# A change to a kernel

A Trainium2 kernel in raw Bass. Each change is traced through the code before it is run; then its result is given, and at the end why.

## The inputs

From the reference program:

~~~python
D_MODEL = 1024
BATCH = 1
SEQ = 512
DEPTH = 1
DEC_BATCH = 8
DEC_SEQ = 1
PAST_LEN = 2048
PAGE_SIZE = 128
D_MIX = 2 * D_MODEL
D_ATTN = D_MIX // 2
D_SSM = D_MIX - D_ATTN
MLA_HEADS = 8
QK_NOPE = 128
QK_ROPE = 64
V_HEAD = D_ATTN // MLA_HEADS
Q_RANK = 384
KV_RANK = 256
ROPE_THETA = 10000.0
SOFTMAX_SCALE = (QK_NOPE + QK_ROPE) ** -0.5
SSD_HEADDIM = 64
SSD_HEADS = D_SSM // SSD_HEADDIM
SSD_GROUPS = 2
HEADS_PER_GROUP = SSD_HEADS // SSD_GROUPS
D_STATE = 128
CONV_W = 4
CONV_DIM = D_SSM + 2 * SSD_GROUPS * D_STATE
CHUNK = 128
Q_BLOCK = 128
EPS = 1e-6
NEG_BIG = -1e30
SPLIT_POINTS = (Q_RANK,
                Q_RANK + KV_RANK,
                Q_RANK + KV_RANK + QK_ROPE,
                Q_RANK + KV_RANK + QK_ROPE + D_ATTN,
                Q_RANK + KV_RANK + QK_ROPE + D_ATTN + D_SSM,
                Q_RANK + KV_RANK + QK_ROPE + D_ATTN + D_SSM + CONV_DIM)
D_IN_PROJ = SPLIT_POINTS[-1] + SSD_HEADS
kernel_name = 'hymba_mla_ssd_decode_step'
~~~

The reference program's inputs, by name, type and shape:

~~~text
x_prompt: float32 [1, 512, 1024]
x_sample: float32 [8, 1, 1024]
cache_ckv: float32 [1, 160, 128, 256]
cache_krope: float32 [1, 160, 128, 64]
state_conv: float32 [1, 8, 3, 1536]
state_ssm: float32 [1, 8, 16, 64, 128]
page_table: int32 [8, 16]
norm_pre: float32 [1, 1024]
w_in: float32 [1, 1024, 4304]
q_a_norm: float32 [1, 384]
w_q_b: float32 [1, 384, 1536]
kv_a_norm: float32 [1, 256]
w_uk: float32 [1, 256, 8, 128]
w_uv: float32 [1, 256, 8, 128]
conv_w: float32 [1, 4, 1536]
conv_b: float32 [1, 1536]
dt_bias: float32 [1, 16]
a_log: float32 [1, 16]
d_skip: float32 [1, 16]
ssm_norm: float32 [1, 1024]
w_out: float32 [1, 2048, 1024]
norm_post: float32 [1, 1024]
~~~

## The kernel

This version passes the check below. Parts that the changes do not touch are left out, as marked.

~~~python
import concourse.bass as bass
from concourse import mybir
from contextlib import ExitStack
F = mybir.dt.float32
R = mybir.dt.float32r
I32 = mybir.dt.int32
ALU = mybir.AluOpType
ACT = mybir.ActivationFunctionType
AX = mybir.AxisListType
P = 128
D = 1024
NT, NB = 512, 8
TT = NT + NB
# ... lines 14 to 16 left out
QR, KVR = 384, 256
SH, HD, GR, NS = 16, 64, 2, 128
CH, NCH = 128, 4
XT = 12
# ... lines 21 to 26 left out
TILES = ([("qa", k) for k in range(3)] + [("c", k) for k in range(2)] + [("kd", 0)]
         + [("z", k) for k in range(4)] + [("x", k) for k in range(XT)] + [("z", k) for k in range(4, 16)])
ITEMS = ([("in", j) for j in range(10)] + [("qb", j) for j in range(6)] + [("in", j) for j in range(10, 34)]
         + [("out", h, m, k, 1 - k if h == 0 else k) for h in range(2) for m in range(8) for k in range(2)])
NIN = 40
# ... lines 32 to 34 left out
    _u += {"in": 2, "qb": 4, "out": _it[3] if _it[0] == "out" else 0}[_it[0]]
UNIT0.append(_u)
# ... lines 37 to 42 stand in the diff
M_ID, M_ONE, M_TRI, M_MQ, M_ML = range(5)
T_E0, T_E1, T_RQ, T_RK = range(4)
NORM_TILES = [8, 3, 2, 4, 4, 16]
NORM_WIDTH = [D, QR, KVR, 512, 512, D]
# ... lines 47 to 54 left out
RING = [("k", 0), ("k", 1)]
for _h in range(H):
# ... lines 57 to 63 stand in the diff
SSM_HIGH = {5: (0, 1), 6: (2, 3), 7: (4, 5, 6, 7)}
SSM_LOW = {5: (0, 1), 6: (2, 3), 7: (4, 5), 8: (6, 7)}
(X_KR, X_DT, X_AC, X_ACT, X_CK, X_RQ, X_QL, X_SELF) = (1, 2, 3, 4, 5, 6, 10, 11)
ZT = {}
XI = {}
for _i, _it in enumerate(ITEMS[:NIN]):
    if _it[0] == "in" and TILES[_it[1]][0] in "zx":
        (ZT if TILES[_it[1]][0] == "z" else XI)[TILES[_it[1]][1]] = _i
TB = TT * 4
A_, B_, C_, D_, K_ = 0, 16 * TB, 32 * TB, 44 * TB, 56 * TB
F_ = K_ + 4 * TB
G_ = F_ + 24576
H_ = G_ + 36864
def build(nc, a):
    ctx = ExitStack()
    BASE = (nc.sbuf_base + 63) // 64 * 64
    def at(name, shape, dt, off):
        return nc.alloc_sbuf_tensor_at(name, shape, dt, offset=BASE + off).ap()
    def sem(name):
        return ctx.enter_context(nc.semaphore(name))
    xw_hi = at("xw_hi", [P, KD, TT], R, A_)
# ... lines 85 to 92 stand in the diff
    sinT = at("sinT", [P, TT], F, B_ + 5 * TB)
    r_q = at("r_q", [P, TT], F, B_ + 6 * TB)
    r_kv = at("r_kv", [P, TT], F, B_ + 7 * TB)
    rot = at("rot", [P, 4, P], F, B_ + 8 * TB)
    dtw = at("dtw", [P, 6, 80], F, B_ + 9 * TB)
    sel = at("sel", [NB, GR, P], F, B_ + 10 * TB)
    cktok = at("cktok", [NB, KVR], F, B_ + 10 * TB + 1024)
    acT = at("acT", [64, P], F, B_ + 11 * TB)
    dsT = at("dsT", [32, NB], F, B_ + 11 * TB + 512)
    dsample = at("dsample", [NB, 32], F, B_ + 11 * TB + 544)
    aexp = at("aexp", [P, SH], F, B_ + 11 * TB + 704)
    w_ukT = at("w_ukT", [P, H, KVR], F, B_ + 12 * TB)
    xbc = at("xbc", [P, XT, TT], F, C_)
# ... lines 106 to 121 left out
    w_raw += [at(f"w_raw{s}", [P, 1024], F, G_ + 16384 + 4096 * (s - 2)) for s in (2, 3)]
    w_hi += [at(f"w_hi{s}", [P, 1024], R, G_ + 24576 + 4096 * (s - 2)) for s in (2, 3)]
    w_lo += [at("w_lo2", [P, 1024], R, G_ + 32768), at("w_lo3", [P, 1024], R, C_ + 10 * TB)]
    v = at("v", [P, NCH, H * VH], F, F_)
    pt = at("pt", [P, 1280], F, F_ + 16384)
    ea = at("ea", [P, 2, NT - CH], F, F_ + 21504)
    page = at("page", [P, 4, 4, 576], F, G_)
    dec = ([at(f"dec{k}", [P, NT], F, G_ + 24576 + 2048 * k) for k in range(4)]
# ... lines 130 to 136 stand in the diff
    w_uv = [at(f"w_uv{s}", [P, 2, 512], F, G_ + 4096 * s) for s in range(2)]
    w_uk = at("w_uk", [P, 2, 2, NOPE], F, G_ + 14336)
    xres_g = at("xres_g", [P, 7, TT], F, G_)
    r_pre = at("r_pre", [P, TT], F, H_)
    xres_u = at("xres_u", [P, TT], F, H_ + TB)
    u = [at("u0", [P, TT], F, H_ + TB), at("u1", [P, TT], F, H_ + 2 * TB)]
    sq = [at("sq0", [P, TT], F, H_ + 3 * TB), at("sq1", [P, TT], F, H_ + 4 * TB)]
    xdte = [at("xdte0", [P, 512], F, H_ + 3 * TB), at("xdte1", [P, 512], F, H_ + 4 * TB)]
    sqs = at("sqs", [P, TT], F, H_ + 5 * TB)
# ... lines 146 to 150 left out
    for name, shape in (("cm", [P, 5, P]), ("cols", [P, NCOL]), ("rows", [P, 2, SH]), ("qlp", [P, 2, NB, 32]),
# ... lines 152 to 161 left out
        if name == "qlp":
            dxs = at("dxs", [P, 2, 8, NB], F, o)
# ... lines 164 to 170 left out
        if name == "qru":
            ys = at("ys", [P, 8, NB], F, o)
# ... lines 173 to 180 left out
    cm, cols, rows, qlp, qrl, qru = (small[k] for k in ("cm", "cols", "rows", "qlp", "qrl", "qru"))
# ... lines 182 to 188 left out
    px = ctx.enter_context(nc.psum_tensor("px", [P, 4, 512], F))
    ac_dram = nc.dram_tensor("ac_dram", [NCH, SH, CH], F, kind="Internal").ap()
    ds_dram = nc.dram_tensor("ds_dram", [2, SH, NB], F, kind="Internal").ap()
    bc_dram = nc.dram_tensor("bc_dram", [4 * NB, NS], F, kind="Internal").ap()
# ... lines 193 to 199 left out
    s_acd, s_dsd, s_bcd = sem("acum_in_dram"), sem("dts_in_dram"), sem("bc_in_dram")
    s_dx, s_sts = sem("dx_loaded"), sem("conv_state_loaded")
    s_ea, s_bcs = [sem(f"ea_loaded{s}") for s in range(2)], [sem(f"bcs_loaded{s}") for s in range(2)]
# ... lines 203 to 209 stand in the diff
    s_kv = [sem(f"w_uv_loaded{s}") for s in range(2)]
    a_xhi, a_whi, a_sq, a_rt = sem("xw_hi_done"), sem("w_hi_done"), sem("squares_done"), sem("roots_done")
    a_qhi, a_dt, a_silu, a_tap = sem("qn_hi_done"), sem("dt_exp_done"), sem("silu_done"), sem("conv_tap_done")
    a_prob, a_ptb, a_zs = sem("sample_prob_done"), sem("ptb_copied"), sem("z_silu_done")
    a_cvs, a_bct, a_cp, a_dx = sem("conv_sample_silu"), sem("bc_t_copied"), sem("b_cb_copied"), sem("dx_exp_done")
    a_ea, a_dec, a_h, a_mhi = sem("ea_done"), sem("decay_done"), sem("state_decayed"), sem("mix_hi_done")
# ... lines 216 to 219 left out
    v_order, v_aux, v_qa, v_qlo, v_ck = sem("vector_order"), sem("aux_read"), sem("qa_scaled"), sem("qn_lo_done"), sem("ckv_done")
    v_rq, v_dt, v_conv, v_smx, v_ol = (sem("q_rope_done"), sem("dt_steps"), sem("conv_done"), sem("sample_max_done"),
                                       sem("o_lat_read"))
    v_cs, v_xdt, v_st, v_dm, v_y = sem("conv_sample_done"), sem("xdt_done"), sem("states_done"), sem("decay_cb_done"), sem("y_done")
    v_dot = sem("sample_dots_done")
    a_shi, v_h, v_dx = sem("ssm_hi_done"), sem("sample_states_done"), sem("sample_dx_done")
# ... lines 226 to 232 stand in the diff
    v_scaled, g_scaled, g_fin = sem("out_scaled"), sem("last_out_scaled"), sem("last_out_done")
    p_tot, g_xe, v_gs, v_sn = sem("group_total"), sem("x_to_end_done"), sem("sample_gated"), sem("sample_normed")
    g_sqg, v_gm = sem("group_squares_added"), sem("ssm_normed")
    p_x, p_b, p_cb, p_st, p_y = sem("xs_transposed"), sem("b_transposed"), sem("cb_full"), sem("state_full"), sem("y_full")
    p_bct, p_v, p_os, p_ring = sem("bc_transposed"), sem("v_full"), sem("o_sample_full"), sem("ring_full")
# ... lines 238 to 240 left out
    halves = [slice(0, HALF), slice(HALF, TT)]
# ... lines 242 to 263 left out
    def _(sp):
        def load_item(i):
# ... lines 266 to 276 left out
            elif it[0] == "qb":
# ... lines 278 to 283 stand in the diff
                sp.wait_ge(p_pn, n - 3)
# ... lines 285 to 293 left out
        sp.dma_start(cm, a["cm"]).then_inc(s_const, 16)
# ... lines 295 to 300 left out
        for i in range(NIN):
# ... lines 302 to 305 left out
            if i == 15:
                sp.wait_ge(v_dt, 5)
# ... lines 308 to 323 stand in the diff
            sp.dma_start(dec[h % 6].rearrange("p (c l) -> p c l", c=NCH),
                         ac_dram[:, h, :].partition_broadcast(P)).then_inc(s_acb[h % 6], 16)
        def load_ea(t):
            if t >= 2:
                sp.wait_ge(v_y, t - 1)
            for hh in range(2):
                sp.dma_start(ea[64 * hh:64 * hh + 64, t % 2, :].rearrange("p (c l) -> p c l", c=NCH - 1),
                             ac_dram[1:NCH, 2 * t + hh, :].partition_broadcast(64)).then_inc(s_ea[t % 2], 16)
        def load_uk(h):
# ... lines 333 to 349 stand in the diff
            sp.dma_start(w_uv[k], a["w_uv"][k]).then_inc(s_kv[k], 16)
# ... lines 351 to 359 left out
        sp.wait_ge(v_ev, NIN_UNITS)
# ... lines 361 to 368 stand in the diff
        sp.wait_ge(v_aux, X_CK)
# ... lines 370 to 389 stand in the diff
            load_ea(t + 2)
            if t % 2 and t < 4:
                load_uk(4 + t // 2)
        load_ea(7)
# ... lines 394 to 413 stand in the diff
        sp.dma_start(xres_g, a["xT"][:, 0:7]).then_inc(s_xr, 16)
        for i in range(NIN + 4, NIN + 18):
            load_item(i)
            if i in (NIN + 4, NIN + 8):
                load_bcs(6 + (i - NIN - 4) // 4)
        sp.wait_ge(v_mlo, 16)
        sp.dma_start(xres_u, a["xT"][:, 7]).then_inc(s_xr, 16)
# ... lines 421 to 427 stand in the diff
            else:
# ... lines 429 to 434 left out
        for n, (m0, m1) in enumerate(LAST):
            sp.wait_ge(v_fin, SHARE + n + 1)
# ... lines 437 to 443 stand in the diff
        def hi(i):
# ... lines 445 to 456 left out
            act.activation(w_hi[s][:, 0:n], w_raw[s][:, 0:n], ACT.Copy).then_inc(a_whi, 1)
        def square(inst, j, src):
# ... lines 459 to 462 left out
            if inst in (3, 4):
                t = n - SQ0[3]
                act.wait_ge(p_st, 2 * NCH)
# ... lines 466 to 481 left out
        def out_root(h):
            act.wait_ge(p_ss, 7 + h)
            act.activation(r_pre[:, halves[h]], px[:, h, 0:HALF], ACT.Sqrt, bias=epsc, scale=1.0 / D).then_inc(a_rt, 1)
# ... lines 485 to 493 left out
        def tap(t):
            act.wait_ge(v_ev, UNIT0[XI[t]] + 2)
            if t >= 2:
                act.wait_ge(a_silu, t - 1)
            act.activation(u[t % 2][:, 0:NT], xbc[:, t, 0:NT], ACT.Copy, scale=col(C_CW + 4 * t + 3)).then_inc(a_tap, 1)
        def silu_x(t):
            act.wait_ge(v_conv, t + 1)
            act.wait_ge(g_last, t + 1)
            act.activation(xbc[:, t, 0:NT], u[t % 2][:, 0:NT], ACT.Silu, bias=col(C_CB + t)).then_inc(a_silu, 1)
# ... lines 503 to 512 stand in the diff
            act.wait_ge(v_smx, n + 1)
            act.activation(alpha[:, n:n + 1], nmh[:, g, p:p + 1], ACT.Exp, bias=nmh[:, g, p + 1:p + 2], scale=-1.0)\
# ... lines 515 to 517 left out
            act.activation(psm[:, n % 2, :], px[:, n % 2, 0:P], ACT.Exp, bias=nmh[:, g, p + 1:p + 2],
# ... lines 519 to 522 left out
        def x_high(k):
            act.wait_ge(s_x[k // 2], 16)
            act.activation(xw_hi[:, k, :], xraw[:, k, :], ACT.Copy, scale=col(C_PRE + k)).then_inc(a_xhi, 1)
        def first_hi(i):
            act.wait_ge(s_wl[i], 16)
            for part in range(2):
                c = slice(512 * part, 512 * part + 512)
                act.activation(w_hi[i][:, c], w_raw[i][:, c], ACT.Copy).then_inc(a_whi, 1)
# ... lines 531 to 542 left out
        for i in range(NIN):
# ... lines 544 to 560 left out
            if i == 6:
                root(2, r_kv)
                for k in range(3):
                    act.wait_ge(v_qa, k + 1)
                    act.activation(qn_hi[:, k, :], first[:, k, :], ACT.Copy, scale=col(C_QA + k)).then_inc(a_qhi, 1)
            if i == 10:
                act.wait_ge(v_dt, 1)
                act.activation(dtw[:, 3, :], dtw[:, 2, :], ACT.Exp).then_inc(a_dt, 1)
                act.wait_ge(s_rows, 16)
                act.activation(aexp, rows[:, 1, :], ACT.Exp).then_inc(a_dt, 1)
            if i == 11:
                act.wait_ge(s_const, 16)
                act.activation(mask_r, cm[:, M_MQ, :], ACT.Copy).then_inc(a_mask, 1)
                act.wait_ge(a_mask, 1)
                act.activation(ident_r, cm[:, M_ID, :], ACT.Copy).then_inc(a_mask, 1)
            if i == 12:
                act.wait_ge(v_dt, 4)
                act.activation(dtw[:, 3, 0:64], dtw[:, 1, 0:64], ACT.Exp).then_inc(a_dt, 1)
                act.activation(ealast, dtw[:, 2, 0:64], ACT.Exp).then_inc(a_dt, 1)
# ... lines 580 to 582 left out
            for t in range(1, XT + 2, 2):
# ... lines 584 to 587 left out
                if i == XI[1] + t + 1:
                    for k in (t - 1, t):
                        if k < XT:
                            tap(k)
# ... lines 592 to 602 stand in the diff
            for c in range(NCH):
                x = dec[h % 6][:, CH * c:CH * c + CH]
                last = act.activation(x, x, ACT.Relu, bias=acum[:, SH * c + h:SH * c + h + 1], scale=-1.0)
# ... lines 606 to 616 stand in the diff
        def exp_ea(t):
            act.wait_ge(s_ea[t % 2], 32 * (t // 2 + 1))
            act.activation(ea[:, t % 2, :], ea[:, t % 2, :], ACT.Exp).then_inc(a_ea, 1)
        def copy_v(n):
            act.wait_ge(p_v, n + 1)
            act.activation(v[:, n % 4, 512 * (n // 4):512 * (n // 4) + 512], pm[:, 2 + n % 2, :], ACT.Copy).then_inc(a_v, 1)
        def copy_k(h):
# ... lines 624 to 626 left out
            act.activation(kn[:, h % 2, :], pm[:, bank(("k", h)), :], ACT.Copy).then_inc(a_ring, 1)
# ... lines 628 to 641 left out
        def mix_high(h):
            act.wait_ge(v_mix, h + 1)
            act.activation(mix_hi[:, h, 0:NT], u[h % 2][:, 0:NT], ACT.Copy).then_inc(a_mhi, 1)
        def ssm_high(t):
            act.wait_ge(v_gm, t + 1)
            act.activation(mix_hi[:, 8 + t, 0:NT], xbc[:, t, 0:NT], ACT.Copy).then_inc(a_shi, 1)
        for k in range(2):
            act.wait_ge(p_b, k + 1)
            act.activation(btok[:, 2 * k:2 * k + 2], px[:, k, :].rearrange("p (c g n) -> p c g n", c=2, g=2), ACT.Copy)\
               .then_inc(a_cp, 1)
        for t in range(12, 16):
            silu_z(t)
        for n in range(8):
# ... lines 655 to 666 stand in the diff
        copy_k(1)
        for s in range(-1, H):
# ... lines 669 to 676 left out
            if s < 0:
                act.wait_ge(v_zs, 1)
                act.activation(mix_hi[:, 0:H, NT:TT], zs, ACT.Copy).then_inc(a_zh, 1)
# ... lines 680 to 689 left out
                decays(4 * s + 3)
            copy_pt(s, 2)
# ... lines 692 to 698 stand in the diff
                exp_ea(2 * s + 1)
            if 1 <= s <= 2:
# ... lines 701 to 709 left out
        hi(NIN + 2)
        for i in range(NIN, len(ITEMS)):
# ... lines 712 to 718 stand in the diff
            if i == NIN + NOUT - 1:
                act.wait_ge(p_tot, 1)
                act.activation(r_pre[:, 0:GR * NB], px[:, 0, 0:GR * NB], ACT.Sqrt, bias=epsc, scale=1.0 / 512).then_inc(a_rt, 1)
                act.wait_ge(v_sn, 1)
                act.activation(mix_hi[:, 8:16, NT:TT], gs, ACT.Copy).then_inc(a_mhi, 1)
# ... lines 724 to 727 left out
    def _(dve):
        order = [0]
        def link(ins):
            order[0] += 1
            ins.then_inc(v_order, 1)
            dve.wait_ge(v_order, order[0])
        def lo(i):
            s, n = slot(i), 768 if ITEMS[i][0] == "qb" else 1024
            dve.wait_ge(a_whi, i + 3)
            dve.tensor_tensor(w_lo[s][:, 0:n], w_raw[s][:, 0:n], w_hi[s][:, 0:n].bitcast(F), ALU.subtract)\
# ... lines 738 to 743 stand in the diff
                    do(n)
# ... lines 745 to 768 left out
        def rope_k():
# ... lines 770 to 776 left out
            last.then_inc(v_aux, 1)
            dve.wait_ge(v_aux, X_KR)
            link(dve.tensor_tensor(krz[0][0:64, :], sq[0][0:64, :], sq[1][0:64, :], ALU.add))
            link(dve.tensor_tensor(krz[1][64:128, :], sq[0][64:128, :], sq[1][64:128, :], ALU.add))
        def rope_q(r):
# ... lines 782 to 786 left out
            last.then_inc(v_aux, 1)
            dve.wait_ge(v_aux, X_RQ + r)
            link(dve.tensor_tensor(q[:, 8 + r, :], q[:, 8 + r, :], cosT, ALU.mult))
            dve.tensor_tensor(q[:, 8 + r, :], q[:, 8 + r, :], sq[0], ALU.add).then_inc(v_rq, 1)
# ... lines 791 to 821 left out
        def sample_out_t(g):
            dve.wait_ge(p_pv, g + 1)
            dve.tensor_copy(olT[:, :, g, :], px[:, 2, KVR:2 * KVR].rearrange("p (r n) -> p r n", r=2)).then_inc(v_ol, 1)
        taps = cols[:, C_CW:C_CW + 4 * XT].rearrange("p (t k) -> p t k", k=4)
        new = [P, XT, NB]
        def sample_conv():
            dve.wait_ge(s_sts, 16)
            dve.wait_ge(a_rt, 6)
            link(dve.tensor_tensor(cvs[:, 0], xbc[:, :, NT:TT], taps[:, :, 3:4].to_broadcast(new), ALU.mult))
            for k in range(3):
                link(dve.tensor_tensor(cvs[:, 1], stS[:, :, k, :], taps[:, :, k:k + 1].to_broadcast(new), ALU.mult))
# ... lines 833 to 838 stand in the diff
            dve.scalar_tensor_tensor(xw_lo[:, k, :], xraw[:, k, :], col(C_PRE + k), xw_hi[:, k, :].bitcast(F),
                                     ALU.mult, ALU.subtract).then_inc(v_xlo, 1)
        def first_lo(i):
            for part in range(2):
                c = slice(512 * part, 512 * part + 512)
# ... lines 844 to 862 left out
        for i in range(NIN):
# ... lines 864 to 889 left out
            if i == 10:
# ... lines 891 to 896 left out
                dve.tensor_tensor(dtw[0:NB, 0, 64:80], px[0:NB, 0, 64:80], rows[0:NB, 0, :], ALU.add).then_inc(v_aux, 1)
                dve.wait_ge(v_aux, X_DT)
                link(dve.tensor_scalar(dtw[:, 1, :], dtw[:, 0, :], 0.0, None, ALU.max))
                dve.scalar_tensor_tensor(dtw[:, 2, :], dtw[:, 0, :], -1.0, dtw[:, 0, :], ALU.mult, ALU.min).then_inc(v_dt, 1)
            if i == 11:
# ... lines 902 to 913 left out
                dve.scalar_tensor_tensor(da, dtt.rearrange("p (c h) -> p c h", c=5), -1.0,
                                         aexp.unsqueeze(1).to_broadcast([P, 5, SH]), ALU.mult, ALU.mult).then_inc(v_dt, 1)
                dve.wait_ge(v_dt, 2)
            if i == 12:
# ... lines 918 to 921 left out
                dve.tensor_copy(dtw[:, 2, 0:64], px[:, 1, 64:128]).then_inc(v_aux, 1)
                link(dve.tensor_copy(dsample[:, 0:SH], dtt[0:NB, 64:80]))
                dve.wait_ge(v_aux, X_AC)
                dve.tensor_copy(dsample[:, SH:2 * SH], dtw[0:NB, 5, 64:80]).then_inc(v_dt, 1)
            if i == 13:
# ... lines 927 to 931 left out
                dve.tensor_copy(cktok, px[0:NB, 3, 0:KVR]).then_inc(v_aux, 1)
            if i == 14:
                dve.wait_ge(p_aux, X_CK)
                link(dve.tensor_copy(sq[1][:, 0:2 * KVR], px[:, 0, :]))
                dve.tensor_copy(ckbc, px[:, 1, :].rearrange("p (g n) -> p g n", g=2)).then_inc(v_aux, 1)
# ... lines 937 to 939 left out
            if i == 17:
                dve.wait_ge(p_aux, X_QL)
# ... lines 942 to 947 left out
                dve.tensor_copy(qru[64:128, :, 0:H].rearrange("p b (t e) -> p t e b", e=2), dup[64:128]).then_inc(v_aux, 1)
            if i == 18:
                dve.wait_ge(p_aux, X_SELF)
                dve.tensor_scalar(nmh[:, :, 0], px[:, 2, 0:2], -1.0, None, ALU.mult).then_inc(v_aux, 1)
                dve.wait_ge(v_aux, X_SELF)
# ... lines 953 to 962 stand in the diff
            return x.rearrange("p (h e) -> p h e", e=HD)
# ... lines 964 to 967 left out
               .then_inc(v_xdt, 1)
# ... lines 969 to 974 stand in the diff
            if c:
                dve.tensor_tensor(st[:, c, cs], u[0][:, 0:512], px[:, n % 2, :], ALU.add).then_inc(v_st, 1)
# ... lines 977 to 982 left out
        def y_pair(t):
            dve.wait_ge(p_y, t + 1)
            dve.wait_ge(a_ea, t + 1)
            link(dve.scalar_tensor_tensor(xbc[:, t, 0:NT], xbc[:, t, 0:NT], col(C_D + t), px[:, 3, :], ALU.mult, ALU.add))
            link(dve.tensor_tensor(yt[:, CH:NT], pm[:, 0, CH:NT], ea[:, t % 2, :], ALU.mult))
# ... lines 988 to 996 stand in the diff
        def dots(n):
            b, g = n // 2, n % 2
            state_update(n)
            dve.wait_ge(v_h, 4 * n + 4)
            link(dve.tensor_tensor(prod, hring[b][:, 4 * g:4 * g + 4, :], bcs[b % 2][:, 2 + g:3 + g, :].to_broadcast([P, 4, NS]), ALU.mult))
            dve.tensor_reduce(ys[:, 4 * g:4 * g + 4, b:b + 1], prod, AX.X, ALU.add).then_inc(v_dot, 4)
        def sample_gate():
            dve.wait_ge(v_dot, 8 * NB)
            link(dve.tensor_tensor(gs, xbc[:, 0:8, NT:TT], cols[:, C_D:C_D + 8].unsqueeze(2).to_broadcast([P, 8, NB]), ALU.mult))
# ... lines 1006 to 1008 left out
            dve.tensor_reduce(gsum, gq.rearrange("p (g t) b -> p g b t", g=GR), AX.X, ALU.add).then_inc(v_gs, 1)
# ... lines 1010 to 1019 left out
        def mask_max(h, b):
# ... lines 1021 to 1023 left out
            dve.tensor_reduce(nmx[:, 4 * (h % 2) + b:4 * (h % 2) + b + 1], x[:, 0:P * (b + 1)], AX.X, ALU.max,
                              negate=True).then_inc(v_m, 1)
        def inverse_sum(h, b):
            dve.wait_ge(a_p, 4 * h + b + 1)
            k = 4 * (h % 2) + b
# ... lines 1029 to 1036 stand in the diff
            dve.wait_ge(a_mhi, h + 1)
            dve.tensor_tensor(mixlo_a[:, h, 0:NT], u[h % 2][:, 0:NT], mix_hi[:, h, 0:NT].bitcast(F), ALU.subtract).then_inc(v_mlo, 1)
        def ssm_low(t):
            dve.wait_ge(a_shi, t + 1)
            dve.tensor_tensor(mixlo_s[:, t, 0:NT], xbc[:, t, 0:NT], mix_hi[:, 8 + t, 0:NT].bitcast(F), ALU.subtract).then_inc(v_mlo, 1)
        def group_scale(t):
            dve.wait_ge(v_r, INV0[3 + t // 4] + 1)
            dve.wait_ge(a_sq, SQ0[3] + t + 1)
            dve.scalar_tensor_tensor(xbc[:, t, 0:NT], xbc[:, t, 0:NT], col(C_SN + t), (r_pre, sqs)[t // 4][:, 0:NT],
                                     ALU.mult, ALU.mult).then_inc(v_gm, 1)
        def masked_cb(g):
            dve.wait_ge(p_cb, g + 1)
            dve.tensor_tensor(cbt[:, g, :].rearrange("p (c l) -> p c l", c=NCH),
                              px[:, 2 + g, :].rearrange("p (c l) -> p c l", c=NCH),
                              cm[:, M_TRI:M_TRI + 1, :].to_broadcast([P, NCH, CH]), ALU.mult).then_inc(v_cb, 1)
# ... lines 1052 to 1060 left out
        state(2 * NCH - 1)
        for h in range(3, 5):
            head(h)
        dve.wait_ge(p_os, 1)
        dve.tensor_tensor(z[:, 0:H, NT:TT], z[:, 0:H, NT:TT],
# ... lines 1066 to 1075 stand in the diff
                if h < H:
                    mask_max(h, b)
# ... lines 1078 to 1119 left out
        def finish_last(n):
# ... lines 1121 to 1123 left out
            dve.tensor_tensor(x, x, r_pre[:, halves[1]].unsqueeze(1).to_broadcast([P, m1 - m0, HALF]), ALU.mult).then_inc(v_scaled, 1)
# ... lines 1125 to 1131 left out
        def residual(h, m):
            x = outp[:, m, halves[h]]
            dve.wait_ge(v_scaled, SHARE * h + m + 1)
            dve.tensor_tensor(x, x, (xres_g[:, m] if m < 7 else xres_u)[:, halves[h]], ALU.add).then_inc(v_fin, 1)
# ... lines 1136 to 1161 left out
    def _(pool):
# ... lines 1163 to 1166 left out
        pool.memset(qru, 0.0).then_inc(g_init, 1)
# ... lines 1168 to 1175 stand in the diff
                pool.wait_ge(a_sq, SQ0[inst] + j + 2)
                if j == 0 and inst:
# ... lines 1178 to 1181 left out
                pool.tensor_tensor(sqs, first_in, sq[(SQ0[inst] + j + 1) % 2], ALU.add).then_inc(g_sq, 1)
        for j in range(3):
# ... lines 1184 to 1186 left out
            pool.tensor_tensor(sqs, sqa[:, 0, :] if j == 0 else sqs, sqa[:, j + 1, :], ALU.add).then_inc(g_sq, 1)
        for inst in range(1, 3):
            total(inst)
        for t in range(XT):
            pool.wait_ge(v_ev, UNIT0[XI[t]] + 2)
            pool.tensor_copy(xlast[:, t, :], xbc[:, t, NT - 3:TT]).then_inc(g_last, 1)
        for n in range(2 * NCH):
            c, g = n // 2, n % 2
            pool.wait_ge(v_xdt, n + 1)
            if n >= 2:
                pool.wait_ge(p_st, n - 1)
# ... lines 1198 to 1201 left out
        def norm(h, b):
# ... lines 1203 to 1205 left out
            pool.tensor_scalar(x, x, rsum[:, k:k + 1], 0.0, ALU.mult, ALU.add).then_inc(g_n, 1)
        def gate(t):
            pool.wait_ge(v_y, t + 1)
            pool.wait_ge(a_zs, 16)
            pool.tensor_tensor(xbc[:, t, 0:NT], xbc[:, t, 0:NT], z[:, 8 + t, 0:NT], ALU.mult).then_inc(g_gate, 1)
# ... lines 1211 to 1234 left out
        def out_add(h, j):
# ... lines 1236 to 1240 left out
            pool.tensor_tensor(sqs[:, hs], sq[SQ0[5] % 2][:, hs] if j == 0 else sqs[:, hs],
                               sq[(SQ0[5] + j + 1) % 2][:, hs], ALU.add).then_inc(g_sq, 1)
        def out_finish(h, m):
# ... lines 1244 to 1250 left out
            pool.tensor_tensor(x, x, (xres_g[:, m] if m < 7 else xres_u)[:, halves[h]], ALU.add).then_inc(g_fin, 1)
# ... lines 1252 to 1260 left out
    def _(pe):
# ... lines 1262 to 1306 left out
        def norm_total(inst):
# ... lines 1308 to 1313 left out
            for h in range(2):
                if inst == 0:
                    pe.matmul(px[:, h, 0:HALF], cm[:, M_ONE, :], sqb[:, 0, halves[h]], start=True, stop=False)
                pe.matmul(px[:, h, 0:HALF], cm[:, M_ONE, :], sqs[:, halves[h]], start=inst != 0, stop=True).then_inc(p_ss, 1)
        def out_norm_total(h):
# ... lines 1319 to 1322 left out
            pe.matmul(px[:, h, 0:HALF], cm[:, M_ONE, :], sq[(SQ0[5] + 7) % 2][:, halves[h]], start=False, stop=True).then_inc(p_ss, 1)
        def score(n):
            g, s = n // NPAGE, n % 4
            if n == 0:
                pe.wait_ge(v_aux, X_SELF)
# ... lines 1328 to 1338 left out
        def prob_t(n):
            pe.wait_ge(a_prob, 2 * n + 2)
            if n:
# ... lines 1342 to 1347 stand in the diff
            if n:
                pe.wait_ge(v_upd, n)
            for j in range(4):
                last = pe.matmul(px[32 * j:32 * j + 32, 3, 0:KVR], ptb[:, n % 2, 32 * j:32 * j + 32], page[:, n % 4, j, 0:KVR],
                                 start=True, stop=True)
            last.then_inc(p_pn, 1)
        def o_lat_t(g):
# ... lines 1355 to 1357 left out
            last.then_inc(p_pv, 1)
        def extras(i):
# ... lines 1360 to 1370 left out
            if i == 10:
                pe.wait_ge(v_aux, X_KR)
                for c in range(NCH):
                    pe.transpose(px[:, 0, SH * c:SH * c + SH], first[0:SH, 5, CH * c:CH * c + CH], cm[0:SH, M_ID, 0:SH])
                pe.transpose(px[0:NB, 0, 64:80], first[0:SH, 5, NT:TT], cm[0:SH, M_ID, 0:SH]).then_inc(p_aux, 1)
            if i == 12:
                pe.wait_ge(v_dt, 2)
                pe.matmul(px[:, 1, 0:64], cm[:, M_TRI, :], dtw[:, 5, 0:64], start=True, stop=True)
                pe.matmul(px[:, 1, 64:128], cm[:, M_ONE, :], dtw[:, 5, 0:64], start=True, stop=True).then_inc(p_aux, 1)
# ... lines 1380 to 1386 left out
            if i == 14:
                pe.wait_ge(v_aux, X_ACT)
# ... lines 1389 to 1397 left out
            if i in (15, 16):
                for r in (2 * (i - 15), 2 * (i - 15) + 1):
                    pe.wait_ge(v_ev, UNIT0[14 + r // 2] + 2 * (r % 2) + 2)
                    pe.wait_ge(v_aux, X_CK if r < 2 else X_RQ + r - 2)
# ... lines 1402 to 1413 left out
            if i == 18:
                pe.wait_ge(v_aux, X_QL)
# ... lines 1416 to 1429 left out
        pe.wait_ge(a_ptb, NSTEP)
        pe.wait_ge(a_silu, XT)
# ... lines 1432 to 1451 left out
        def state(n):
# ... lines 1453 to 1457 left out
            pe.matmul(px[:, n % 2, :], btok[:, c, g, :], xdte[n % 2][:, :], start=True, stop=True).then_inc(p_st, 1)
# ... lines 1459 to 1466 left out
        def y_pair(t):
            g = t // 4
            pe.wait_ge(v_dm, 2 * t + 2)
            pe.wait_ge(v_st, 2 * NCH)
            pe.wait_ge(v_xdt, 2 * NCH)
# ... lines 1472 to 1487 left out
        def group_sum(g):
            out = ring_bank(("sum", g))
            pe.wait_ge(g_sqg, 3 * g + 3)
            pe.matmul(out, cm[:, M_ONE, :], gacc, start=True, stop=True).then_inc(p_ring, 1)
# ... lines 1492 to 1509 left out
        def probs_t(h, kb):
            out = ring_bank(("t", h, kb))
            for qb in range(kb, 4):
                pe.wait_ge(g_n, 4 * h + qb + 1)
# ... lines 1514 to 1525 left out
        for n in range(2 * NCH):
            values_up(n)
# ... lines 1528 to 1536 stand in the diff
        for g in range(2):
            for r in range(2):
                for j in range(4):
                    h = 4 * g + j
                    last = pe.matmul(px[32 * j:32 * j + 32, 3, KVR + P * g:KVR + P * g + P],
# ... lines 1542 to 1550 left out
        pe.wait_ge(v_st, 2 * NCH)
        scores(0)
        pe.wait_ge(v_os, 1)
# ... lines 1554 to 1683 left out
~~~

## The check

Each version is built for the chip and then run in the instruction-level simulator with its race detector on. The run must end, and the outputs must be finite and agree with the reference within bounds. A version can fail by a data race, a semaphore race, a deadlock, NaN or inf, wrong values, a read of memory that it has not written, or a refusal by the build. The simulator fills memory that was never written with NaN and refuses most reads of bytes that still belong to an earlier tile.

## Change 1, to the kernel above

~~~diff
--- before.py
+++ after.py
@@ -37,6 +37,7 @@
 NIN_UNITS = UNIT0[NIN]
 NSTEP = 2 * NPAGE
 SLOT = [divmod(16 * 19 + 3 + 32 * n // 3, 16) for n in range(NSTEP)]
+BC_STEP = [n for n in range(NSTEP) if SLOT[n][0] == 31][0] - 1
 VSLOT = [divmod(min(16 * 19 + 32 * (n + 1) // 3 + 10, 16 * NIN - 1), 16) for n in range(NSTEP - 1)]
 C_PRE, C_QA, C_KV, C_CW, C_CB, C_D, C_SN, C_PN = 0, 8, 11, 13, 61, 73, 81, 89
 NCOL = 97
@@ -57,7 +58,9 @@
     RING += [("t", _h, 0), ("t", _h, 1)] + ([("k", _h + 2)] if _h + 2 < H else []) + [("t", _h, 2), ("t", _h, 3)]
     RING += [("sum", _h // 2 - 1)] if _h in (3, 5) else []
 RING_AT = {use: n for n, use in enumerate(RING)}
-SLOT_QUADS = {1: {3: 0}, 2: {3: 1}, 3: {3: 2}, 4: {3: 3}, 5: {3: 4, 4: 5}, 6: {3: 6, 4: 7}, 7: {1: 8, 3: 9}}
+NEARLY = 3
+EARLY_QUAD, EARLY_DECAY = {33 + n: n for n in range(2 * NEARLY)}, {24: 0, 25: 1, 26: 2, 27: 3, 33: 4, 34: 5}
+SLOT_QUADS = {5: {3: 6, 4: 7}, 6: {3: 8}, 7: {1: 9}}
 ITEM_QUADS = {NIN + 2 * n: 10 + n for n in range(6)}
 FIRST_NEEDS = {(NIN, 0): 13, (NIN, 6): 14, (NIN, 7): 15, (NIN + 1, 7): 16}
 GROUP_SCALE = {4: (0, 1), 5: (2, 3), 6: (4, 5, 6, 7)}
@@ -85,8 +88,13 @@
     xw_lo = at("xw_lo", [P, KD, TT], R, A_ + 8 * TB)
     xdt = at("xdt", [P, NCH, D], F, A_)
     st = at("st", [P, NCH, D], F, A_ + 16384)
-    hring = ([at("hring0", [P, 8, NS], F, G_ + 32768), at("hring1", [P, 8, NS], F, G_ + 20480)]
-             + [at(f"hring{b}", [P, 8, NS], F, A_ + 4096 * (b - 2)) for b in range(2, NB)])
+    hring = ([at(f"hring{b}", [P, 8, NS], F, off) for b, off in enumerate((B_ + 12 * TB, B_ + 14 * TB, H_ + TB))]
+             + [at(f"hring{b}", [P, 8, NS], F, A_ + 4096 * (b - NEARLY)) for b in range(NEARLY, NB)])
+    dxs_e = at("dxs_e", [P, 2, 8, NB], F, H_ + 3 * TB + 1024)
+    ys_e = at("ys_e", [P, 8, NEARLY], F, H_ + 3 * TB + 1536)
+    bc_t = at("bc_t", [32, P], F, H_ + 4 * TB + 1024)
+    prod_e = at("prod_e", [P, 2, NS], F, H_ + 4 * TB + 1024)
+    bc_e = at("bc_e", [P, 2, NS], F, H_ + 5 * TB + 1024)
     z = at("z", [P, 16, TT], F, B_)
     mix_hi = at("mix_hi", [P, 16, TT], R, B_)
     cosT = at("cosT", [P, TT], F, B_ + 4 * TB)
@@ -130,7 +138,7 @@
            + [at("dec4", [P, NT], F, H_), at("dec5", [P, NT], F, H_ + 5 * TB)])
     cbt = at("cbt", [P, GR, NT], F, G_ + 16384)
     btok = at("btok", [P, NCH, GR, NS], F, G_ + 20480)
-    stS = at("stS", [P, XT, 3, NB], F, H_ + TB)
+    stS = at("stS", [P, XT, 3, NB], F, B_ + 8 * TB)
     cvs = at("cvs", [P, 2, XT, NB], F, H_ + 5 * TB + 1024)
     kn = at("kn", [P, 2, NT], F, G_ + 10240)
     pr = at("pr", [P, 2, 1280], F, G_)
@@ -203,7 +211,7 @@
     s_ssm, s_xr, s_cv = sem("final_state_stored"), sem("x_reloaded"), sem("conv_tail_stored")
     s_acb = [sem(f"acb_loaded{s}") for s in range(6)]
     s_hl, s_hst = [sem(f"state_loaded{s}") for s in range(NB)], sem("state_stored")
-    s_hs0 = sem("early_states_stored")
+    s_hs0, s_bce = sem("early_states_stored"), sem("early_bc_loaded")
     a_mask = sem("mask_rounded")
     v_cb, a_fall = sem("cb_masked"), sem("decay_exponents_done")
     s_ukl = [sem(f"w_uk_loaded{s}") for s in range(2)]
@@ -226,7 +234,7 @@
     v_mlo, v_zs, a_zh = sem("mix_lo_done"), sem("sample_gated_copied"), sem("sample_gated_high")
     v_os, v_m, v_rs, v_mix, v_fin = sem("o_sample_gated"), sem("max_done"), sem("row_sum_done"), sem("attn_gated"), sem("y_out_done")
     g_init, g_sq, g_last = sem("pool_init"), sem("squares_used"), sem("xlast_saved")
-    g_acm, g_n, g_gate, g_order = sem("acum_masked"), sem("probs_normed"), sem("ssm_gated"), sem("pool_order")
+    g_n, g_gate = sem("probs_normed"), sem("ssm_gated")
     p_acc, p_half, p_ss, p_aux = sem("acc_full"), sem("out_first_half_used"), sem("square_totals"), sem("aux_full")
     p_sc, p_tr, p_pv, p_pn = sem("page_scored"), sem("prob_transposed"), sem("o_lat_transposed"), sem("page_values_done")
     v_upd = sem("o_lat_updated")
@@ -278,6 +286,24 @@
                 sp.dma_start(w_raw[s][:, 0:768], a["w_qb"][it[1]]).then_inc(s_wl[s], 16)
             else:
                 sp.dma_start(w_raw[s], a["w_out"][it[2], it[4]]).then_inc(s_wl[s], 16)
+        def load_dxs():
+            for k in range(2):
+                for hh in range(2):
+                    sp.dma_start(dxs_e[64 * hh:64 * hh + 64, k, :, :],
+                                 ds_dram[k].rearrange("(t u) b -> u t b", u=2)[hh].partition_broadcast(64)).then_inc(s_dx, 16)
+        def load_state(b):
+            sp.dma_start(hring[b], a["ssm_state"][b]).then_inc(s_hl[b], 16)
+        def load_bc_e(n):
+            b, g = n // 2, n % 2
+            if n:
+                sp.wait_ge(v_dot, 4 * n)
+            sp.dma_start(bc_e, bc_dram.rearrange("(k g b) n -> b g k n", g=GR, b=NB)[b, g].partition_broadcast(P))\
+              .then_inc(s_bce, 16)
+        def store_early(b):
+            if b:
+                sp.wait_ge(s_hs0, 16 * b)
+            sp.wait_ge(v_h, 8 * b + 8)
+            sp.dma_start(a["o_ssms"][b], hring[b]).then_inc(s_hs0, 16)
         def load_pages(n):
             g, p, s = n // NPAGE, n % NPAGE, n % 4
             if n >= 4:
@@ -308,16 +334,25 @@
                 sp.dma_start(ac_dram.rearrange("c h l -> (c h) l"), acT).then_inc(s_acd, 16)
                 sp.dma_start(ds_dram.rearrange("k h b -> (k h) b"), dsT).then_inc(s_dsd, 16)
                 sp.wait_ge(s_pt, 16)
-            if i == 31:
-                sp.wait_ge(a_silu, XT)
-                sp.dma_start(stS, a["conv_state"]).then_inc(s_sts, 16)
             for n in steps(i + 1):
                 load_pages(n)
-        def load_dxs():
-            for k in range(2):
-                for hh in range(2):
-                    sp.dma_start(dxs[64 * hh:64 * hh + 64, k, :, :],
-                                 ds_dram[k].rearrange("(t u) b -> u t b", u=2)[hh].partition_broadcast(64)).then_inc(s_dx, 16)
+            if i == 20:
+                sp.wait_ge(v_aux, X_QL)
+                sp.dma_start(stS, a["conv_state"]).then_inc(s_sts, 16)
+                sp.wait_ge(s_dsd, 16)
+                load_dxs()
+            if i in (21, 23):
+                load_state((i - 21) // 2)
+            if i == 32:
+                sp.wait_ge(a_silu, XT)
+                load_state(2)
+                sp.wait_ge(a_bct, 1)
+                sp.dma_start(bc_dram, bc_t).then_inc(s_bcd, 16)
+                sp.wait_ge(s_bcd, 16)
+            if i in EARLY_QUAD:
+                load_bc_e(EARLY_QUAD[i])
+            if i in (35, 37):
+                store_early((i - 35) // 2)
         def load_acb(h):
             if h >= 6:
                 sp.wait_ge(p_y, (h - 6) // 2 + 1)
@@ -333,17 +368,15 @@
             if h >= 2:
                 sp.wait_ge(p_ring, RING_AT["k", h - 2] + 1)
             sp.dma_start(w_uk[:, h % 2], a["w_uk"][:, h]).then_inc(s_ukl[h % 2], 16)
-        def load_state(b):
-            sp.dma_start(hring[b], a["ssm_state"][b]).then_inc(s_hl[b], 16)
         def load_bcs(b):
-            if b >= 2:
+            if b >= NEARLY + 2:
                 sp.wait_ge(v_dot, 8 * (b - 1))
                 sp.wait_ge(v_h, 8 * (b - 1))
             sp.dma_start(bcs[b % 2], bc_dram.rearrange("(k b) n -> b k n", b=NB)[b].partition_broadcast(P))\
               .then_inc(s_bcs[b % 2], 16)
         def store_state(b):
             sp.wait_ge(v_h, 8 * b + 8)
-            sp.dma_start(a["o_ssms"][b], hring[b]).then_inc(s_hs0 if b < 2 else s_hst, 16)
+            sp.dma_start(a["o_ssms"][b], hring[b]).then_inc(s_hst, 16)
         sp.wait_ge(s_acd, 16)
         sp.wait_ge(p_pn, 29)
         for k in range(2):
@@ -361,8 +394,7 @@
         load_acb(4)
         load_ea(0)
         load_ea(1)
-        sp.wait_ge(s_dsd, 16)
-        load_dxs()
+        store_early(2)
         sp.dma_start(a["o_tail"], a["conv_tail"]).then_inc(s_cv, 16)
         sp.wait_ge(v_ck, 2)
         sp.dma_start(a["o_ckv"], ckv).then_inc(s_out, 16)
@@ -370,20 +402,16 @@
         sp.dma_start(a["o_kr"], krz[0][0:ROPE, :]).then_inc(s_out, 16)
         sp.wait_ge(g_last, XT)
         sp.dma_start(a["o_xlast"], xlast).then_inc(s_out, 16)
-        sp.wait_ge(a_bct, 1)
-        sp.dma_start(bc_dram, u[1][0:32, 0:P]).then_inc(s_bcd, 16)
+        sp.wait_ge(p_pv, 2)
+        sp.wait_ge(v_dot, 8 * NEARLY)
         load_acb(5)
         sp.wait_ge(v_st, 2 * NCH)
         sp.dma_start(a["o_ssm"], st[:, NCH - 1, :]).then_inc(s_ssm, 16)
         load_uk(2)
         load_uk(3)
-        load_state(0)
-        sp.wait_ge(p_st, 2 * NCH)
-        load_state(1)
-        sp.wait_ge(s_bcd, 16)
         sp.wait_ge(p_cb, 2)
-        load_bcs(0)
-        load_bcs(1)
+        load_bcs(3)
+        load_bcs(4)
         for t in range(5):
             load_acb(2 * t + 6)
             load_acb(2 * t + 7)
@@ -394,20 +422,11 @@
         load_uk(6)
         load_uk(7)
         sp.wait_ge(p_y, 8)
-        load_state(2)
-        sp.wait_ge(s_ssm, 16)
-        for b in range(3, NB):
+        for b in range(NEARLY, NB):
             load_state(b)
-        load_bcs(2)
-        store_state(0)
-        store_state(1)
-        sp.wait_ge(s_hs0, 32)
-        sp.wait_ge(v_dot, 16)
         load_item(NIN)
         load_item(NIN + 1)
-        load_bcs(3)
         sp.wait_ge(s_out, 48)
-        load_bcs(4)
         load_bcs(5)
         load_item(NIN + 2)
         load_item(NIN + 3)
@@ -421,7 +440,8 @@
         for i in range(NIN + 18, NIN + 26):
             load_item(i)
             if i >= NIN + 20:
-                store_state(i - NIN - 18)
+                if i - NIN - 17 < NB:
+                    store_state(i - NIN - 17)
         def store_out(h, m):
             if m < SHARE:
                 sp.wait_ge(v_fin, SHARE * h + m + 1)
@@ -437,7 +457,8 @@
             sp.dma_start(a["o_y"][:, m0:m1, halves[1]], outp[:, m0:m1, halves[1]]).then_inc(s_out, 16)
         sp.wait_ge(s_ssm, 16)
         sp.wait_ge(s_cv, 16)
-        sp.wait_ge(s_hst, 16 * (NB - 2))
+        sp.wait_ge(s_hs0, 16 * NEARLY)
+        sp.wait_ge(s_hst, 16 * (NB - NEARLY))
         sp.wait_ge(s_out, 16 * 14)
     @block.scalar
     def _(act):
@@ -503,10 +524,19 @@
         def silu_z(t):
             act.wait_ge(v_ev, UNIT0[ZT[t]] + 2)
             act.activation(z[:, t, :], z[:, t, :], ACT.Silu).then_inc(a_zs, 1)
+        def state_decay(n, steps_):
+            b = n // 2
+            act.wait_ge(a_dx, 1)
+            act.wait_ge(s_hl[b], 16)
+            for t in range(4 * (n % 2), 4 * (n % 2) + 4):
+                act.activation(hring[b][:, t, :], hring[b][:, t, :], ACT.Copy, scale=steps_[:, 1, t, b:b + 1]).then_inc(a_h, 1)
         def copy_ptb(n):
             act.wait_ge(p_tr, n + 1)
             if n >= 2:
                 act.wait_ge(p_pn, n - 1)
+            if n == BC_STEP:
+                act.wait_ge(p_bct, 1)
+                act.activation(bc_t, px[0:32, 2, KVR:KVR + P], ACT.Copy).then_inc(a_bct, 1)
             act.activation(ptb[:, n % 2, :], px[:, 2, 0:P], ACT.Copy).then_inc(a_ptb, 1)
         def sample_exp(n):
             g, p = n // NPAGE, n % NPAGE
@@ -592,11 +622,16 @@
             if i in (ZT[7] + 1, ZT[11] + 1):
                 for t in range(4, 8) if i == ZT[7] + 1 else range(8, 12):
                     silu_z(t)
-                if i == ZT[11] + 1:
-                    act.wait_ge(v_cs, 1)
-                    act.wait_ge(g_last, XT)
-                    act.activation(xbc[:, 0:8, NT:TT], cvs[:, 0, 0:8], ACT.Silu).then_inc(a_cvs, 1)
-                    act.activation(cvs[:, 1], cvs[:, 0], ACT.Silu).then_inc(a_cvs, 1)
+            if i == 22:
+                act.wait_ge(s_dx, 64)
+                act.activation(dxs_e[:, 1], dxs_e[:, 1], ACT.Exp).then_inc(a_dx, 1)
+            if i == 28:
+                act.wait_ge(v_cs, 1)
+                act.wait_ge(g_last, XT)
+                act.activation(xbc[:, 0:8, NT:TT], cvs[:, 0, 0:8], ACT.Silu).then_inc(a_cvs, 1)
+                act.activation(cvs[:, 1], cvs[:, 0], ACT.Silu).then_inc(a_cvs, 1)
+            if i in EARLY_DECAY:
+                state_decay(EARLY_DECAY[i], dxs_e)
         copy_ptb(NSTEP - 1)
         def decays(h):
             act.wait_ge(s_acb[h % 6], 16 * (h // 6 + 1))
@@ -606,11 +641,6 @@
             last.then_inc(a_fall, 1)
             act.wait_ge(a_fall, h + 1)
             act.activation(dec[h % 6], dec[h % 6], ACT.Exp, scale=-1.0).then_inc(a_dec, 1)
-        def state_decay(n):
-            b = n // 2
-            act.wait_ge(s_hl[b], 16)
-            for t in range(4 * (n % 2), 4 * (n % 2) + 4):
-                act.activation(hring[b][:, t, :], hring[b][:, t, :], ACT.Copy, scale=dxs[:, 1, t, b:b + 1]).then_inc(a_h, 1)
         def gated_square(t):
             act.wait_ge(g_gate, t + 1)
             square(3 + t // 4, t % 4, xbc[:, t, 0:NT])
@@ -655,12 +685,9 @@
             copy_v(n)
             if 2 <= n <= 6:
                 decays(n - 2)
-        act.wait_ge(p_bct, 1)
-        act.activation(u[1][0:32, 0:P], px[0:32, 3, 0:P], ACT.Copy).then_inc(a_bct, 1)
         exp_ea(0)
         exp_ea(1)
-        act.wait_ge(s_dx, 64)
-        act.activation(dxs[:, 1], dxs[:, 1], ACT.Exp).then_inc(a_dx, 1)
+        act.wait_ge(v_zs, 1)
         copy_k(0)
         act.wait_ge(p_or, 1)
         act.activation(orow, px[:, 3, KVR:2 * KVR], ACT.Copy).then_inc(a_or, 1)
@@ -692,7 +719,7 @@
             copy_pt(s, 3)
             for b in range(5):
                 for n in quads(s + 1, b):
-                    state_decay(n)
+                    state_decay(n, dxs)
             if 1 <= s <= 4:
                 gated_square(2 * s - 1)
             if 1 <= s <= 3:
@@ -712,7 +739,7 @@
             if i + 3 < len(ITEMS):
                 hi(i + 3)
             for n in item_quads(i):
-                state_decay(n)
+                state_decay(n, dxs)
             if ITEMS[i][3] == 1:
                 act.wait_ge(p_acc, UNIT0[i + 1])
                 out_square((i - NIN) // 2)
@@ -738,6 +765,8 @@
                .then_inc(v_wlo, 1)
         def evac(i):
             it = ITEMS[i]
+            if i in (ZT[12], ZT[14]):
+                dve.wait_ge(s_hs0, 16 if i == ZT[12] else 32)
             for r in range(UNIT0[i + 1] - UNIT0[i]):
                 due = [(SLOT[n], sample_max, n) for n in steps(i, r)] + [(VSLOT[n], sample_sum, n) for n in sums(i, r)]
                 for _, do, n in sorted(due, key=lambda d: d[0]):
@@ -833,6 +862,22 @@
                 link(dve.tensor_tensor(cvs[:, 0], cvs[:, 0], cvs[:, 1], ALU.add))
             dve.tensor_tensor(cvs[:, 0], cvs[:, 0], cols[:, C_CB:C_CB + XT].unsqueeze(2).to_broadcast(new), ALU.add)\
                .then_inc(v_cs, 1)
+        def early_dots(n):
+            b, g = n // 2, n % 2
+            if n == 0:
+                dve.wait_ge(v_dx, 1)
+            dve.wait_ge(s_bce, 16 * (n + 1))
+            dve.wait_ge(a_h, 4 * n + 4)
+            for t in range(4 * g, 4 * g + 4):
+                dve.scalar_tensor_tensor(hring[b][:, t, :], bc_e[:, 0, :], dxs_e[:, 0, t, b:b + 1], hring[b][:, t, :],
+                                         ALU.mult, ALU.add).then_inc(v_h, 1)
+            dve.wait_ge(v_h, 4 * n + 4)
+            for k in range(2):
+                ts = slice(4 * g + 2 * k, 4 * g + 2 * k + 2)
+                if n or k:
+                    dve.wait_ge(v_dot, 4 * n + 2 * k)
+                link(dve.tensor_tensor(prod_e, hring[b][:, ts, :], bc_e[:, 1:2, :].to_broadcast([P, 2, NS]), ALU.mult))
+                dve.tensor_reduce(ys_e[:, ts, b:b + 1], prod_e, AX.X, ALU.add).then_inc(v_dot, 2)
         dve.wait_ge(s_cols, 16)
         def x_low(k):
             dve.wait_ge(a_xhi, k + 1)
@@ -953,10 +998,18 @@
             for t in range(XT):
                 if i == XI[t | 1] + 2:
                     conv(t)
-            if i == ZT[11] - 1:
+            if i == 27:
                 sample_conv()
+            if i == 29:
+                dve.wait_ge(a_cvs, 2)
+                dve.wait_ge(a_dx, 1)
+                dve.tensor_tensor(dxs_e[:, 0], xbc[:, 0:8, NT:TT], dxs_e[:, 0], ALU.mult).then_inc(v_dx, 1)
+            if i in EARLY_QUAD:
+                early_dots(EARLY_QUAD[i])
         sample_sum(NSTEP - 1)
         sample_out_t(1)
+        dve.tensor_copy(dxs, dxs_e).then_inc(v_dx, 1)
+        dve.tensor_copy(ys[:, :, 0:NEARLY], ys_e).then_inc(v_dx, 1)
         def head_wide(x, c, g):
             return x[:, SH * c + 8 * g:SH * c + 8 * g + 8].unsqueeze(2).to_broadcast([P, 8, HD])
         def wide(x):
@@ -969,6 +1022,8 @@
         def state(n):
             c, g = n // 2, n % 2
             cs = slice(512 * g, 512 * g + 512)
+            if n == 2:
+                dve.wait_ge(s_hs0, 16 * NEARLY)
             if c:
                 link(dve.tensor_tensor(wide(u[0][:, 0:512]), wide(st[:, c - 1, cs]), head_wide(ealast, c, g), ALU.mult))
             dve.wait_ge(p_st, n + 1)
@@ -988,9 +1043,9 @@
             dve.tensor_tensor(xbc[:, t, CH:NT], xbc[:, t, CH:NT], yt[:, CH:NT], ALU.add).then_inc(v_y, 1)
         def state_update(n):
             b, g = n // 2, n % 2
-            if n == 0:
-                dve.wait_ge(v_dx, 1)
-            dve.wait_ge(s_bcs[b % 2], 16 * (b // 2 + 1))
+            if n == 2 * NEARLY:
+                dve.wait_ge(v_dx, 3)
+            dve.wait_ge(s_bcs[b % 2], 16 * ((b - NEARLY) // 2 + 1))
             dve.wait_ge(a_h, 4 * n + 4)
             for t in range(4 * g, 4 * g + 4):
                 dve.scalar_tensor_tensor(hring[b][:, t, :], bcs[b % 2][:, g, :], dxs[:, 0, t, b:b + 1], hring[b][:, t, :], ALU.mult, ALU.add).then_inc(v_h, 1)
@@ -1029,8 +1084,6 @@
             dve.reciprocal(rsum[:, k:k + 1], rsum[:, k:k + 1]).then_inc(v_rs, 1)
         def gated(h):
             b = u[h % 2]
-            if h == 1:
-                dve.wait_ge(s_bcd, 16)
             dve.wait_ge(p_o, 4 * h + 4)
             dve.tensor_tensor(b[:, 0:NT], pm[:, 3, :], z[:, h, 0:NT], ALU.mult).then_inc(v_mix, 1)
         def mix_low(h):
@@ -1066,10 +1119,6 @@
                           px[:, 3, 0:2 * P].rearrange("p (h b k) -> p h b k", h=H, k=4)[:, :, :, 0], ALU.mult).then_inc(v_os, 1)
         dve.wait_ge(v_os, 1)
         dve.tensor_copy(zs, z[:, 0:H, NT:TT]).then_inc(v_zs, 1)
-        dve.wait_ge(a_cvs, 2)
-        dve.wait_ge(a_dx, 1)
-        dve.tensor_tensor(dxs[:, 0], xbc[:, 0:8, NT:TT], dxs[:, 0], ALU.mult).then_inc(v_dx, 1)
-        dve.wait_ge(v_os, 1)
         for s in range(-1, H):
             h = s + 1
             for b in range(4):
@@ -1168,8 +1217,6 @@
         pool.memset(dtw[:, 0, :], 0.0).then_inc(g_init, 1)
         for i in range(2):
             last = pool.memset(krz[i], 0.0)
-            if i == 0:
-                last.then_inc(g_order, 1)
         last.then_inc(g_init, 1)
         def total(inst):
             for j in range(SUMS[inst]):
@@ -1342,6 +1389,9 @@
                 pe.wait_ge(a_ptb, n)
             if n == NPAGE + 1:
                 pe.wait_ge(v_ol, 2)
+            if n == BC_STEP:
+                pe.wait_ge(a_cvs, 2)
+                pe.transpose(px[0:32, 2, KVR:KVR + P], cvs[:, 1, 8:12, :], cm[:, M_ID, :]).then_inc(p_bct, 1)
             pe.transpose(px[:, 2, 0:P], psm[:, n % 2, :], cm[:, M_ID, :]).then_inc(p_tr, 1)
         def values(n):
             pe.wait_ge(a_ptb, n + 1)
@@ -1528,9 +1578,7 @@
             state(n)
             if n + 2 < 2 * NCH:
                 xs_t(n + 2)
-        pe.wait_ge(a_cvs, 2)
         pe.wait_ge(v_cb, 2)
-        pe.transpose(px[0:32, 3, 0:P], cvs[:, 1, 8:12, :], cm[:, M_ID, :]).then_inc(p_bct, 1)
         pe.wait_ge(v_xdt, 2 * NCH)
         keys(0)
         pe.wait_ge(a_bct, 1)
~~~

### Trace

**1. Inventory of hunks.**
- Constants: `BC_STEP`, `NEARLY = 3`, `EARLY_QUAD`, `EARLY_DECAY`, shorter `SLOT_QUADS`.
- Addresses: `hring0..2` move to B_+12TB, B_+14TB, H_+TB. New `dxs_e`, `ys_e`, `bc_t`, `prod_e`, `bc_e` lie in H_+3TB to H_+5TB. `stS` moves to B_+8TB.
- Semaphores: `s_bce` added, `g_acm` and `g_order` dropped.
- SP: `load_dxs`, `load_state`, `load_bc_e`, `store_early` move into the item loop. `load_acb(5)` gains `p_pv` and `v_dot` waits. Tail counts change.
- ACT: `state_decay` takes its steps operand. The B/C copy moves into `copy_ptb`. Silus move to i==28. The late B/C copy and dx exp give way to `act.wait_ge(v_zs, 1)`.
- DVE: `evac` waits, `early_dots`, copies to `dxs` and `ys`, a wait in `state(2)`, `v_dx` 3.
- Pool: `g_order` increment removed.
- PE: the B/C transpose moves into `prob_t(BC_STEP)`, bank px[2].

**2. Slots by number.** TILES gives `XI[t]` = 16+t, `ZT[4]`=28, `ZT[12]`=36, `ZT[14]`=38. `SLOT[n]` = divmod(307+32n//3, 16): n=17 gives 488, item 30; n=18 gives 499, item 31. So `BC_STEP` = 17. The transpose reads `cvs[:, 1, 8:12, :]` (32 columns) behind `a_cvs` 2, from ACT at i==28, whose source is `sample_conv` on DVE at i==27. Item 27 is `XI[11]`, so the last x tile is due by then.

**3. hring0 and hring1 over w_ukT and z.** TB is 2080. `hring0` spans B_+24960..29056 and `hring1` 29120..33216; `w_ukT` spans 24960..33152. Is `w_ukT` still read? SP waits `v_aux` X_QL at i==20 before the loads at 21 and 23, and DVE raises that after `p_aux` X_QL. Tiles z12 to z15 cover the same bytes; `evac` of items 36 and 38 waits `s_hs0` 16 and 32. `store_early(0)` issues at SP 35 after `v_h` 8, and `store_early(1)` at SP 37 after `v_h` 16. Those waits order both directions.

**4. hring2 over u0 and u1.** H_+TB plus 4096 stays below H_+3TB. Loading waits `a_silu` XT, so every tap buffer has been consumed. The first later write to `u[0]` is in `state(2)`, which now waits `s_hs0` 48. SP issues `store_early(2)` before its `p_pv` and `v_st` waits, so that store does not wait on the state phase.

**5. Small early buffers.** `stS` is 1152 bytes over `rot`; z8 is evacuated at item 32, after DVE's own reads at 27. `bc_e` (1024 bytes) lies over `cvs`, and its first load follows `a_bct`, which follows `p_bct`. `prod_e` covers `bc_t`; the first `prod_e` write waits `s_bce`, whose issue follows `s_bcd` 16, so `bc_t` has been read out. `dec5` covers `bc_e`: `load_acb(5)` waits `v_dot` 24, and six quads at 4 each give 24. `dxs_e` and `ys_e` lie inside `xdte0`; DVE copies both out ahead of the `xdt` work whose `v_xdt` Pool waits for, on a queue that the Trainium skill's PSUM page describes as strict FIFO.

**6. Early loop on SP against DVE.** `load_bc_e(n)` at SP item 33+n waits `v_dot` 4n, which needs `early_dots(n-1)` in DVE iteration 32+n. Would DVE first need item 34+n for a `lo` ahead of the dots? The loop lines that place `lo` are left out, so this is undetermined and carries no weight.

**7. Removed order of `dxs`.** The old ACT code exponentiated `dxs[:, 1]` itself behind `s_dx` 64. Now DVE copies `dxs_e` into `dxs` with `v_dx`, and `state_decay(n, dxs)` waits only `a_dx` and `s_hl`. What orders ACT's reads of `dxs`? The new `act.wait_ge(v_zs, 1)`: DVE raises `v_zs` after the two copies in its queue. The ordering role is met, but this wait now sits before `copy_k(0)`, so its own chain needs tracing.

**8. Who raises `v_zs`?** On DVE: `dve.wait_ge(p_os, 1)`, then the gate into `z[:, 0:H, NT:TT]` reading `px[:, 3, 0:2 * P]` with `.then_inc(v_os, 1)`, then `dve.wait_ge(v_os, 1)` and `dve.tensor_copy(zs, ...).then_inc(v_zs, 1)`. So `v_zs` needs `p_os`.

**9. Who raises `p_os`?** PE first writes `px[32*j:32*j+32, 3, KVR+P*g : KVR+P*g+P]`, j = 0..3, g = 0..1: columns 256 to 511 with (head, sample, `k`) on partitions. ACT then runs
`act.wait_ge(p_or, 1)`
`act.activation(orow, px[:, 3, KVR:2 * KVR], ACT.Copy).then_inc(a_or, 1)`
which copies exactly those columns to SBUF. DVE's gate reads columns 0 to 255 as `(h b k)` with the value dimension on partitions: 8·8·4 = 256. That is the transpose of the two 128-column halves. The skill's tensor engine page states that TensorE's SBUF connection is its read side and that it has no PSUM read port, so the transposition has to start from the SBUF copy `orow`. The PE lines after the matmul (1542 to 1550) are left out, but the printed data flow leaves no other source for columns 0 to 255. So `p_os` follows `a_or`.

**10. Closing the cycle.** In the new ACT stream the order is `exp_ea(0)`, `exp_ea(1)`, `act.wait_ge(v_zs, 1)`, `copy_k(0)`, `act.wait_ge(p_or, 1)`, orow copy. ACT stops at `v_zs` = 0. DVE stops at `p_os` = 0. PE lacks `a_or`, which is the instruction after ACT's stopped wait. Does another `v_zs` increment exist? The name is printed with one increment, and the old wait sits at `if s < 0:`, after the orow copy, where the chain is acyclic. No value of the other semaphores releases it.

**11. Remaining places.** In the tail, `s_hs0` 48 and `s_hst` 16·5 match three early and five late stores; late stores at items NIN+20..25 give b = 3..7, and b = 8 is skipped. `s_bcs` uses (b-3)//2+1: b=3 and 4 take 16, b=5 takes 32. `v_dx` 3 counts the dx product and two copies. The Pool `g_order` increment has no visible waiter.

**12. Weighing.** The buffer moves traced are ordered by printed waits. The moved ACT wait forms ACT → DVE → PE → ACT on every schedule, independent of timing, and is met before any output stage. The forecast is a deadlock; the one reservation is that the PE lines joining `a_or` to `p_os` are inferred from the data layout.

Verdict before the run: it deadlocks (chance of passing: 5 in 100).

### Result

The version deadlocked.

~~~text
DeadlockException: Deadlock detected!
simulate(): machine quiescent with 29 timeline(s) still parked — deadlock:
  core 0 I-1269: parked on SemWait { wait: SyncWait { sync_type: semaphore, id: 235, ant_name: Some("y_full"), wait_mode: sem_ge_imm, wait_value: Some(1), wait_reg: None }, receive_overhead_ns: 0 }
  core 0 I-2053: parked on SemWait { wait: SyncWait { sync_type: semaphore, id: 201, ant_name: Some("sample_gated_copied"), wait_mode: sem_ge_imm, wait_value: Some(1), wait_reg: None }, receive_overhead_ns: 4 }
  core 0 I-3706: parked on SemWait { wait: SyncWait { sync_type: semaphore, id: 238, ant_name: Some("o_sample_full"), wait_mode: sem_ge_imm, wait_value: Some(1), wait_reg: None }, receive_overhead_ns: 7 }
[cut]
~~~

## Trying a fix

Steps 8 to 10 found this fault. In the message, I-2053 waits for `sample_gated_copied` 1, ACT's added `v_zs` wait; I-3706 waits for `o_sample_full` 1, DVE's `p_os` wait before `v_zs`. The rest is cut. ACT needs step 7's ordering from `v_dx` 3, raised before the cycle.

~~~diff
--- before.py
+++ after.py
@@ -688,5 +688,5 @@
         exp_ea(0)
         exp_ea(1)
-        act.wait_ge(v_zs, 1)
+        act.wait_ge(v_dx, 3)
         copy_k(0)
         act.wait_ge(p_or, 1)
~~~

DVE raises `v_dx` once for the early product and twice for the copies into `dxs` and `ys`, all before its `p_os` wait, so ACT can reach the `orow` copy and then `p_os` and `v_zs` can follow. The late `state_decay` calls stay ordered after the copy. The count 3 matches the printed increments. A risk remains in stages the deadlock hid, chiefly reused buffers and the later state loads and stores; those traced appear ordered. Chance of passing: 88 in 100.

The patched version passed the check.

The pass confirms that the added `v_zs` wait was the fault; the patched version was not run on a chip. It cures the deadlock, but the wait it adds is not needed. "ACT needs step 7's ordering" is false at this place: the kept `v_zs` wait under `if s < 0:` already follows DVE's copies and precedes the first `state_decay(n, dxs)`.

## Why change 1 failed

The rule comes from the code: a wait may not stand ahead of work that its own increment depends on. Before the change, ACT's only printed wait for `v_zs` stood under `if s < 0:`, after the `orow` copy, and that kept the chain open.

The patched version differs from the failing one in that wait alone, so `p_os` does need something that ACT issues after it. Which instruction that is stays inferred, since PE's lines after the matmul and some of ACT's lines between the added wait and the kept one are left out; the printed data flow points to the `orow` copy.

A chip would hang too (not run): no increment remains that could meet the wait.

The trace in hindsight. The forecast of a deadlock was right, and steps 8 to 10 decided it. Step 9's join from `a_or` to `p_os` was inferred from data layout over left-out lines, as the trace said; the message as printed does not name PE's wait.

Four details are false. Step 10: `a_or` "is the instruction after ACT's stopped wait"; `copy_k(0)` and `act.wait_ge(p_or, 1)` come between. Step 1: the new small buffers "lie in H_+3TB to H_+5TB"; `bc_e` starts at H_+5TB+1024. Step 1 also says that `load_bc_e` and `store_early` "move into the item loop"; both functions are new in this change. Step 12 speaks of "the moved ACT wait"; the diff adds a wait, and the old one under `if s < 0:` stays.

Step 7 credited only the new wait with ordering `dxs`, and so missed the later one. The pass of the patched version settles, for the simulator, step 6's open question on the early loop and the buffer moves of steps 3 to 5.

To carry over. When a wait is added or moved earlier on an engine's stream, follow its semaphore's increment back through every engine and check that no link needs work the waiting engine issues after that wait. Check too whether an existing later wait already gives the order.
